# A change to a kernel

A Trainium2 kernel in Tile. Each change is traced through the code before it is run; then its result is given, and at the end why.

## The inputs

From the reference program:

~~~python
D_MODEL = 1024
BATCH = 1
SEQ = 256
DEPTH = 2
GRID_W = 64
CTX_LEN = 256
HEAD_DIM = 64
A_HEADS = 4
A_VDIM = 2 * HEAD_DIM
A_WIDTH = A_HEADS * A_VDIM
B_HEADS = 8
B_KV_HEADS = 2
B_REP = B_HEADS // B_KV_HEADS
B_WIDTH = B_HEADS * HEAD_DIM
A_Q_COLS = A_HEADS * 2 * HEAD_DIM
A_K_COLS = A_HEADS * 2 * HEAD_DIM
A_V_COLS = A_WIDTH
B_Q_COLS = B_HEADS * HEAD_DIM
B_K_COLS = B_KV_HEADS * HEAD_DIM
B_V_COLS = B_KV_HEADS * HEAD_DIM
IN_COLS = A_Q_COLS + A_K_COLS + A_V_COLS + B_Q_COLS + B_K_COLS + B_V_COLS
IN_SPLITS = (A_Q_COLS,
             A_Q_COLS + A_K_COLS,
             A_Q_COLS + A_K_COLS + A_V_COLS,
             A_Q_COLS + A_K_COLS + A_V_COLS + B_Q_COLS,
             A_Q_COLS + A_K_COLS + A_V_COLS + B_Q_COLS + B_K_COLS)
MIX_WIDTH = A_WIDTH + B_WIDTH
CONV_WIDTH = 3
MLP_HIDDEN = 4 * D_MODEL
ROPE_THETA = 10000.0
ROPE_FREQS = HEAD_DIM // 4
Q_BLOCK = 128
N_EVEN = (DEPTH + 1) // 2
N_ODD = DEPTH // 2
N_MOD = 6
EPS = 1e-6
DEPTH_2 = 1
def setup_inputs(seed=0):
    out = dict(first_inputs(seed))
    for name, value in second_inputs(seed + 1).items():
        if name != "x":
            out[name + "_2"] = value
    return out
def setup_inputs(seed=0):
    import zlib
    import numpy as np
    out = dict(_drawn_inputs(seed))
    spreads = {}
    factors = {'diff_lambda': 8.0,
     'diff_subln_g': 8.0,
     'q_norm_g': 8.0,
     'k_norm_g': 8.0,
     'conv_b': 8.0,
     'moba_q_gain_2': 5.832,
     'moba_k_gain_2': 4.59,
     'ffn_norm_g_2': 8.0,
     'peer_w_q_2': 3.982,
     'peer_sub_keys_2': 3.956,
     'peer_u_2': 4.364,
     'peer_v_2': 3.966}
    for name, (base, spread) in spreads.items():
        noise = np.random.default_rng([zlib.crc32(name.encode()), seed]).standard_normal(out[name].shape)
        drawn = base * np.exp(spread * noise) if base else spread * noise
        out[name] = __import__('jax').numpy.asarray(drawn.astype(out[name].dtype))
    for name, factor in factors.items():
        out[name] = (out[name] * factor).astype(out[name].dtype)
    return out
~~~

## The kernel

This version passes the check below. Parts that the changes do not touch are left out, as marked.

~~~python
import math
from contextlib import ExitStack, contextmanager
import numpy as np
import concourse.bass as bass
import concourse.tile as tile
from concourse import mybir
F32 = mybir.dt.float32
F32R = mybir.dt.float32r
BF16 = mybir.dt.bfloat16
I32 = mybir.dt.int32
U32 = mybir.dt.uint32
AF = mybir.ActivationFunctionType
OP = mybir.AluOpType
AX = mybir.AxisListType
PSUM = bass.MemoryType.PSUM
DRAM = bass.MemoryType.DRAM
D = 1024
KD = 8
S = 256
NT = 2
HID = 4096
ALPHA = float(4 ** 0.25)
EPS = 1e-6
NEG = -1e30
GRID_W = 64
LAM_INIT = 0.8 - 0.6 * math.exp(0.0)
RECT = ((0, 1, 16), (1, 2, 8), (2, 4, 5), (4, 8, 3), (8, 16, 1))
NCAND = sum((b - a) * w for a, b, w in RECT)
TL = 384
CD = 448
VG = D - CD
AHEAD = 6
LEAD = 10
NV = (2, 2)
FROM = 132
HOT, LAG = 8, 4
ROWS = 7
ORDERED = tuple(getattr(mybir.EngineType, e) for e in ("Activation", "DVE", "PE", "Pool"))
ENG0 = ("vs", "ss")
ENG1 = ("vs", "vv")
def shape_constants():
    f = np.float32
    t = np.arange(S)
    inv = (f(10000.0) ** (-np.arange(16, dtype=f) / f(16))).astype(f)
    ang = np.stack([t // GRID_W, t % GRID_W], -1).astype(f)[:, :, None] * inv
    c, s = np.cos(ang).astype(f), np.sin(ang).astype(f)
    rope_c = np.stack([c, c], 2).reshape(S, 64)
    rope_s = np.stack([-s, s], 2).reshape(S, 64)
    inv = (f(10000.0) ** (-np.arange(32, dtype=f) / f(32))).astype(f)
    ang = t.astype(f)[:, None] * inv[None]
    c, s = np.cos(ang).astype(f), np.sin(ang).astype(f)
    rot_c = np.concatenate([c, c], 1)
    rot_s = np.concatenate([-s, s], 1)
    tabs = np.stack([rope_c, rope_s, rot_c, rot_s], 1).reshape(2, 128, 4, 64)
    lg = np.log1p(-np.exp2(-5.0 - np.arange(8)))
    i = np.arange(128)
    rel = i[None, :] - i[:, None]
    tt = np.arange(S)[:, None]
    dec = np.stack([np.exp(tt * lg), 0.125 * np.exp(-tt * lg)], 1).reshape(2, 128, 2, 8).astype(f)
    causal = (rel >= 0).astype(f)
    m = np.arange(TL)
    dist = 255 - m
    n = np.maximum(dist, 0)
    nf = np.maximum(n, 1).astype(f)
    large = 16 + (np.log(nf / f(16)).astype(f) / f(math.log(2048 / 16)) * f(16)).astype(np.int32)
    buck = np.where(n < 16, n, np.minimum(large, 31))
    oh = np.zeros((33, TL), f)
    oh[buck, m] = 1.0
    oh[:, dist < 0] = 0.0
    oh[32, dist < 0] = 1.0
    ident = np.eye(128, dtype=f)
    iota = np.broadcast_to(np.arange(128, dtype=f), (128, 128)).copy()
    sel = np.zeros((4, 32, 2), f)
    sel[:, 0, 0] = sel[:, 1, 1] = 1.0
    return {"k_sel": sel.reshape(128, 2), "k_tabs": np.ascontiguousarray(tabs.astype(f)), "k_dec": dec, "k_causal": causal, "k_oh": oh, "k_ident": ident,
            "k_iota": iota}
class Net:
    def __init__(self, tc, ins, out, dbg):
        self.tc, self.nc, self.i, self.out, self.dbg = tc, tc.nc, ins, out, dbg
        self.bg = []
        self.n, self.pace, self.credit = 0, 1.0, 0.0
        self.rows, self.mod, self.gate = {}, {}, {}
    def name(self, p):
        self.n += 1
        return f"{p}{self.n}"
    def dump(self, key, ap):
        if self.dbg and key in self.dbg:
            self.nc.sync.dma_start(self.dbg[key], ap)
    def tick(self):
        self.credit += self.pace
        while self.credit >= 1.0:
            self.credit -= 1.0
            if self.bg and next(self.bg[0], 0) is None:
                self.bg.pop(0)
    def finish(self, g):
        for _ in g:
            pass
        if g in self.bg:
            self.bg.remove(g)
    def mm3(self, ps, a, b, ak, bk, start, stop):
        nc = self.nc
        nc.tensor.matmul(ps, ak(a[0]), bk(b[0]), start=start, stop=False, skip_group_check=True)
        nc.tensor.matmul(ps, ak(a[0]), bk(b[1]), start=False, stop=False, skip_group_check=True)
        self.last = nc.tensor.matmul(ps, ak(a[1]), bk(b[0]), start=False, stop=stop, skip_group_check=True)
    def slab(self, src, k0, c0, w=512, pool=None, aside=False):
        nc = self.nc
        self.tick()
        raw = self.raw.tile([128, 2, 512], F32, name="raw")
        nc.sync.dma_start(raw[:, :, :w], src[k0 * 128:(k0 + 2) * 128, c0:c0 + w].rearrange("(k p) n -> p k n", p=128))
        pool = pool or self.wsp
        hi = pool.tile([128, 2, 512], F32R, name="whi")
        lo = pool.tile([128, 2, 512], F32R, name="wlo")
        nc.scalar.activation(hi[:, :, :w], raw[:, :, :w], AF.Copy)
        (nc.gpsimd if aside else nc.vector).tensor_tensor(lo[:, :, :w], raw[:, :, :w], hi[:, :, :w].bitcast(F32),
                                                          op=OP.subtract)
        return hi, lo
    def split(self, full, hi, lo):
        self.nc.scalar.activation(hi, full, AF.Copy)
        return self.nc.vector.tensor_tensor(lo, full, hi.bitcast(F32), op=OP.subtract)
    def acc(self):
        return self.ps.tile([128, 512], F32, name="acc", bufs=4)
    def wk(self):
        return self.ps.tile([128, 512], F32, name="wk", bufs=4)
    def rsqrt(self, x, n):
        nc = self.nc
        p = self.sm
        t = p.tile([128, 16], I32, name="rs_i")
        y = p.tile([128, 16], F32, name="rs_y", bufs=8)
        z = p.tile([128, 16], F32, name="rs_z")
        nc.vector.tensor_scalar(t[:, :n], x.bitcast(I32), 1, None, op0=OP.arith_shift_right)
        nc.vector.tensor_scalar(y[:, :n].bitcast(I32), t[:, :n], -1.0, float(0x5f3759df), op0=OP.mult, op1=OP.add)
        for _ in range(3):
            nc.vector.tensor_tensor(z[:, :n], y[:, :n], y[:, :n], op=OP.mult)
            nc.vector.scalar_tensor_tensor(z[:, :n], z[:, :n], -0.5, x, op0=OP.mult, op1=OP.mult)
            nc.vector.scalar_tensor_tensor(y[:, :n], z[:, :n], 1.5, y[:, :n], op0=OP.add, op1=OP.mult)
        return y[:, :n]
    def rsqrt_of_sum(self, ss):
        nc = self.nc
        v = self.sm.tile([128, 1], F32, name="rv_v")
        nc.vector.tensor_scalar(v, ss, 1.0 / D, EPS, op0=OP.mult, op1=OP.add)
        y = self.sm.tile([128, 1], F32, name="rv_y")
        z = self.sm.tile([128, 1], F32, name="rv_z")
        q = self.sm.tile([128, 1], F32, name="rv_q")
        nc.scalar.activation(q, ss, AF.Sqrt, bias=self.eps, scale=1.0 / D)
        nc.vector.reciprocal(y, q)
        nc.vector.tensor_tensor(z, y, y, op=OP.mult)
        nc.vector.scalar_tensor_tensor(z, z, -0.5, v, op0=OP.mult, op1=OP.mult)
        o = self.sm.tile([128, 1], F32, name="rv_o", bufs=6)
        nc.vector.scalar_tensor_tensor(o, z, 1.5, y, op0=OP.add, op1=OP.mult)
        return o
    def rms(self, src):
        nc = self.nc
        j = self.wd.tile([128, D], BF16, name="junk", bufs=1)
        ss = self.sm.tile([128, 1], F32, name="rms_s")
        nc.scalar.activation(j, src, AF.Square, accum_out=ss)
        return self.rsqrt_of_sum(ss)
    def transpose_in(self, src, t, hT, A=None, B=None, kd=KD):
        nc = self.nc
        sl = slice(t * 128, (t + 1) * 128)
        for g in range(kd // 4):
            ks = slice(g * 4, g * 4 + 4)
            pair = isinstance(hT, tuple)
            full = self.wd.tile([128, 4, 128], F32, name="full", bufs=3) if pair else hT[:, ks, sl]
            p = self.wk()
            for k in range(4):
                nc.tensor.transpose(p[:, k * 128:(k + 1) * 128], src[:, (g * 4 + k) * 128:(g * 4 + k + 1) * 128],
                                    self.ident)
            if A is None:
                nc.vector.tensor_copy(full, p.rearrange("p (k n) -> p k n", k=4))
            else:
                for k in range(4):
                    kk = g * 4 + k
                    pk = p[:, k * 128:(k + 1) * 128]
                    if k % 2:
                        nc.scalar.activation(full[:, k, :], pk, AF.Identity, scale=A[:, kk:kk + 1],
                                             bias=0.0 if B is None else B[:, kk:kk + 1])
                    elif B is None:
                        ins = nc.vector.tensor_scalar(full[:, k, :], pk, A[:, kk:kk + 1], None, op0=OP.mult)
                    else:
                        nc.vector.tensor_scalar(full[:, k, :], pk, A[:, kk:kk + 1], B[:, kk:kk + 1],
                                                op0=OP.mult, op1=OP.add)
            if pair:
                ins = self.split(full, hT[0][:, ks, sl], hT[1][:, ks, sl])
        return ins
    def hT(self):
        return tuple(self.hp.tile([128, KD, S], F32R, name="hT", bufs=4) for _ in range(2))
    def x8(self, shape, dt=F32):
        return self.xp.tile(shape, dt, name="x8", bufs=3)
    def bcast(self, src, off, n=D, name="gb", pool=None, bufs=2):
        g = (pool or self.wd).tile([128, n], F32, name=name, bufs=bufs)
        self.nc.gpsimd.dma_start(g, bass.AP(tensor=src.tensor, offset=src.offset + off, ap=[[0, 128], [1, n]]))
        return g
    def lin_T(self, src, c0, n, acts, k=KD, skew=(), last=None, aside=()):
        for c in range(0, n, 512):
            w = min(512, n - c)
            slabs = {}
            for p0 in range(0, len(acts), 2):
                pair = acts[p0:p0 + 2]
                ps = [self.acc() for _ in pair]
                for k0 in range(0, k, 2):
                    if k0 not in slabs:
                        slabs[k0] = self.slab(src, k0, c0 + c, w, last if c + 512 >= n else None, c // 512 in aside)
                order = [(k0, x) for k0 in range(0, k, 2) for x in range(len(pair))]
                if c // 512 in skew:
                    order.sort(key=lambda o: o[1])
                for k0, x in order:
                    h, t = pair[x]
                    s = slice(t * 128, (t + 1) * 128)
                    for m in range(2):
# ... lines 210 to 214 left out
    def lin_F(self, hT, src, c0, first=False):
        if first:
            for (h, t), c, ps in self.lin_T(src, c0, 512, [(hT, 0), (hT, 1)], skew=(0,), aside=(0,)):
                o = self.wd.tile([128, 512], F32, name="mr", bufs=2)
# ... lines 219 to 235 left out
    def ada(self, l, g):
# ... lines 237 to 239 left out
        b = self.adp.tile([128, 512], F32, name="adab", bufs=1)
# ... lines 241 to 248 left out
        for n in range(2 * KD + 1):
            if n < 2 * KD:
                k, f = divmod(n, 2)
                raw[n] = self.adp.tile([128, 1024], F32, name="adaw", bufs=2)
# ... lines 253 to 263 left out
        rows = self.adp.tile([128, 512], F32, name="adar", bufs=2)
# ... lines 265 to 267 left out
        if g:
            gt = self.dr.tile([D], F32, name=f"gate{l}{g}")
# ... lines 270 to 274 left out
    def ada_fm(self, rows, name):
        nc = self.nc
        p = self.wk()
        for c in range(4):
            nc.tensor.transpose(p[:, c * 128:(c + 1) * 128], rows[:, c * 128:(c + 1) * 128], self.ident)
        t = self.cp.tile([128, 2, 16], F32, name=name)
        pv = p.rearrange("p (c j m) -> p m j c", c=4, j=4)
        for m in range(2):
            nc.vector.tensor_copy(t[:, m, :].rearrange("p (j c) -> p j c", j=4), pv[:, m, :, :])
        return t
    def add_norm(self, t, ps, gate):
        nc = self.nc
        r = self.wd.tile([128, D], F32, name="resid", bufs=2)
        sm = self.sm.tile([128, 2], F32, name="ln_s")
# ... lines 289 to 293 left out
        nm = self.sm.tile([128, 1], F32, name="ln_m")
        nc.vector.scalar_tensor_tensor(nm, sm[:, 0:1], sm[:, 1:2], self.rD, op0=OP.add, op1=OP.mult)
        j = self.wd.tile([128, D], BF16, name="junk", bufs=1)
        ss = self.sm.tile([128, 1], F32, name="ln_q")
        nc.scalar.activation(j, r, AF.Square, bias=nm, accum_out=ss)
        rs = self.rsqrt_of_sum(ss)
        nc.vector.tensor_scalar(r, r, nm, rs, op0=OP.add, op1=OP.mult)
        return r
    def affine_x(self, t, r, g, b):
        nc = self.nc
        nc.vector.tensor_tensor(self.X[:, t, :], r, g, op=OP.mult)
        nc.vector.tensor_tensor(self.X[:, t, :], self.X[:, t, :], b, op=OP.add)
    def affine_fm(self, gcol, bcol, sc, sh, name):
        nc = self.nc
        A = self.cp.tile([128, 8], F32, name=name + "A")
        B = self.cp.tile([128, 8], F32, name=name + "B")
        nc.vector.scalar_tensor_tensor(A, sc, 1.0, gcol, op0=OP.add, op1=OP.mult)
        nc.vector.scalar_tensor_tensor(B, sc, 1.0, bcol, op0=OP.add, op1=OP.mult)
        nc.vector.tensor_tensor(B, B, sh, op=OP.add)
        return A, B
    def mlp(self, l, hT, done, vectors):
# ... lines 315 to 317 left out
        def up(j):
            hid = self.x8([128, 2, 4, S], F32R)
            hids[j] = (hid[:, 0], hid[:, 1])
            for bs, ts, ps in self.lin_F(hT, w1, j * 512, first=(j == 0)):
                r = self.wd.tile([128, 512], F32, name="mr", bufs=2).rearrange("p (n t) -> p n t", n=ps.shape[1])
                nc.scalar.activation(r, ps, AF.Relu)
                nc.vector.tensor_tensor(r, r, r, op=OP.mult)
                self.split(r, hids[j][0][:, bs, ts], hids[j][1][:, bs, ts])
# ... lines 326 to 344 left out
        with self.tc.tile_pool(name=f"wx{l}", bufs=4, reuse_waits="tile") as wx:
# ... lines 346 to 352 left out
def staggered(n, first, second, lag):
    held = {}
    for k in range(n + lag):
        if k < n:
            held[k] = first(k)
        if k >= lag:
            second(k - lag, held.pop(k - lag))
def rope_apply(net, z, nh, cosT, sinT, dst, halfview, rstd=None):
    nc = net.nc
    n = nh * 64
    t1 = net.wa.tile([128, 512], F32, name="rp1", bufs=1)
    t2 = net.wa.tile([128, 512], F32, name="rp2", bufs=1)
# ... lines 365 to 383 left out
def head_rms(net, z, nh, scale=None):
    nc = net.nc
    n = nh * 64
    j = net.wa.tile([128, 512], F32, name="rp1", bufs=1)
    nc.scalar.activation(j[:, :n], z, AF.Square, scale=1.0 if scale is None else scale)
    ss = net.sm.tile([128, 8], F32, name="hss")
    nc.vector.tensor_reduce(ss[:, :nh], j[:, :n].rearrange("p (h d) -> p h d", h=nh), axis=AX.X, op=OP.add)
    nc.vector.tensor_scalar(ss[:, :nh], ss[:, :nh], 1.0 / 64, EPS, op0=OP.mult, op1=OP.add)
    r = net.rsqrt(ss[:, :nh], nh)
    if scale is not None:
        nc.vector.tensor_scalar(r, r, scale, None, op0=OP.mult)
    return r
def trans4(net, src, dst, n=4):
    nc = net.nc
    p = net.wk()
    for k in range(n):
        nc.tensor.transpose(p[:, k * 128:(k + 1) * 128], src[:, k * 128:(k + 1) * 128], net.ident)
    nc.scalar.activation(dst, p[:, :n * 128].rearrange("p (k t) -> p k t", k=n), AF.Copy)
def softmax_rows(net, sc, e):
    nc = net.nc
    m = net.sm.tile([128, 1], F32, name="smx")
    nc.vector.tensor_reduce(m, sc, axis=AX.X, op=OP.max, negate=True)
    ss = net.sm.tile([128, 1], F32, name="sms")
    nc.scalar.activation(e, sc, AF.Exp, bias=m, accum_out=ss)
    r = net.sm.tile([128, 1], F32, name="smr")
    nc.vector.reciprocal(r, ss)
    return r
def start(net, hL, hC):
    nc, tc, i = net.nc, net.tc, net.i
    w = i["attn_w_in"][0]
    m00 = net.cp.tile([128, 2, KD, 2], F32, name="m00")
    acts = [(hC, 0), (hC, 1), (hL, 0), (hL, 1)]
    ps = [net.acc() for _ in acts]
    with tc.tile_pool(name="start", bufs=1, reuse_waits="tile") as st:
        bias = st.tile([128, 2, KD], F32, name="bias")
        nc.sync.dma_start(bias, i["k_b00"])
        sel = st.tile([128, 2], F32, name="sel")
# ... lines 421 to 423 left out
        def modulation(k):
            a = st.tile([128, KD, 2, 128], F32, name="a00", bufs=3)
# ... lines 426 to 435 left out
            r = st.tile([128, 2, 128], F32, name="r00", bufs=2)
# ... lines 437 to 446 left out
        def products(k, _):
            for j, (h, t) in enumerate(acts):
                s = slice(t * 128, (t + 1) * 128)
                net.mm3(ps[j], h, sl[k], lambda q: q[:, k, s], lambda b: b[:, k % 2, :], k == 0, k == KD - 1)
        staggered(KD, modulation, products, 1)
    return list(zip(acts, ps))
def first_attention(net, hL, hC, kps):
    nc, tc, i = net.nc, net.tc, net.i
    w = i["attn_w_in"][0]
    with tc.tile_pool(name="at", bufs=1, reuse_waits="tile") as ap:
        net.wa = ap
        qA = net.wd.tile([128, 4, S], F32, name="gb", bufs=2)
        kA = net.x8([128, 4, 512])
        qB = net.wd.tile([128, 4, S], F32, name="gb", bufs=2)
        kB = ap.tile([128, 2, 512], F32, name="kB")
        vA = net.x8([128, 4, 512])
        vB = ap.tile([128, 4, 128], F32, name="vB")
# ... lines 464 to 467 left out
        lv = ap.tile([128, 4, 64], F32, name="lv")
        nc.gpsimd.dma_start(lv, bass.AP(tensor=i["diff_lambda"].tensor, offset=i["diff_lambda"].offset,
                                        ap=[[0, 128], [64, 4], [1, 64]]))
        lj = ap.tile([128, 64], F32, name="lj")
        ls = ap.tile([128, 2], F32, name="ls")
# ... lines 473 to 477 left out
        nlam = ap.tile([128, 1], F32, name="nlam")
# ... lines 479 to 481 left out
        gt = ap.tile([128, NT, 6, 64], F32, name="gt")
# ... lines 483 to 493 left out
        def key_tile(h, t):
            return (2 if h is hL else 0) + t
        def qk_chunk(acts, dstq):
            for (h, t), ps in acts:
                o = net.wa.tile([128, 512], F32, name="qk_o", bufs=2)
                if h is hL:
                    rope_apply(net, ps, 8, *((net.tabs[:, t, 0, :], net.tabs[:, t, 1, :]) if dstq is kA else
                                        (gt[:, t, 4, :], gt[:, t, 5, :])), o, (2, 16))
                else:
                    nc.scalar.activation(o, ps, AF.Copy)
                kt = key_tile(h, t) if dstq is kA else t
                trans4(net, o, dstq[:, :, kt * 128:(kt + 1) * 128])
# ... lines 506 to 508 left out
        def a_weights(t):
            s = slice(t * 128, (t + 1) * 128)
            ps = {}
            def scores(h):
                e = net.wd.tile([128, 2, 512], F32, name="resid", bufs=2)
# ... lines 514 to 519 left out
                nr = net.sm.tile([128, 1], F32, name="nr")
# ... lines 521 to 524 left out
            def turn(h, e):
                net.tick()
                ps[h] = ap.tile([128, 4, 128], F32, name="pT", bufs=4)
                trans4(net, e[:, 0, :], ps[h])
            staggered(4, scores, turn, 1)
            return ps
        def a_out(t, ps):
# ... lines 532 to 537 left out
            j = ap.tile([128, 512], F32, name="rp1", bufs=1)
            nc.scalar.activation(j, o_ps, AF.Square)
            ss = net.sm.tile([128, 8], F32, name="hss")
            nc.vector.tensor_reduce(ss[:, :4], j.rearrange("p (h d) -> p h d", h=4), axis=AX.X, op=OP.add)
            nc.vector.tensor_scalar(ss[:, :4], ss[:, :4], 1.0 / 128, EPS, op0=OP.mult, op1=OP.add)
            rs = net.rsqrt(ss[:, :4], 4)
            o = ap.tile([128, 512], F32, name="qk_o", bufs=2)
            ov = o.rearrange("p (h d) -> p h d", h=4)
# ... lines 546 to 548 left out
            f = ap.tile([128, 4, 128], F32, name="pT", bufs=4)
# ... lines 550 to 556 left out
        for (h, t), c, ps in net.lin_T(w, 2048, 256, ctx + lat):
            kt = key_tile(h, t)
            rs = head_rms(net, ps[:, 0:128], 2)
            o = net.wa.tile([128, 128], F32, name="bk_o", bufs=2)
# ... lines 561 to 568 left out
            od = net.wa.tile([128, 2, 2, 64], F32, name="bk_d", bufs=2)
# ... lines 570 to 572 left out
        for (h, t), c, ps in net.lin_T(w, 1536, 512, lat):
            rs = head_rms(net, ps, 8)
            o = net.wa.tile([128, 512], F32, name="qk_o", bufs=2)
# ... lines 576 to 579 left out
        def b_scores(n):
            t, h = divmod(n, 8)
            net.tick()
            r = slice(64 * (h % 2), 64 * (h % 2) + 64)
            if h % 2 == 0:
                e_b[0] = net.wd.tile([128, 2, 512], F32, name="resid", bufs=2)
            e = e_b[0][:, h % 2, :]
            sc = net.wk()
            nc.tensor.matmul(sc, qB[r, h // 2, t * 128:(t + 1) * 128], kB[r, h // 4, :], start=True, stop=True)
            rr = softmax_rows(net, sc, e)
            nc.vector.tensor_scalar(e, e, rr, None, op0=OP.mult)
            return e
        def b_out(n, e):
# ... lines 593 to 596 left out
            pT = ap.tile([128, 4, 128], F32, name="pT", bufs=4)
# ... lines 598 to 603 left out
            if h == 7:
                s = slice(t * 128, (t + 1) * 128)
                f = ap.tile([128, 4, 128], F32, name="pT", bufs=4)
# ... lines 607 to 610 left out
def conv_mix(net, hT, vec, yT):
# ... lines 612 to 615 left out
    with tc.tile_pool(name="cv", bufs=1, reuse_waits="tile") as cp:
        for half in range(2):
            gc = cp.tile([128, 4, S], F32, name="gc", bufs=2)
            up = cp.tile([128, 4, S + 2], F32, name="up", bufs=2)
            y = cp.tile([128, 4, S], F32, name="cy", bufs=2)
# ... lines 621 to 636 left out
def second_mixer(net, hT, rs, done):
# ... lines 638 to 640 left out
    with tc.tile_pool(name="m2", bufs=1, reuse_waits="tile") as mp:
# ... lines 642 to 648 left out
        for a in range(2):
            for (h, t), c, ps in net.lin_T(w, 512 * a, 512, act, skew=(0,) if a == 0 else (), aside=(0,) if a == 0 else ()):
                o = mp.tile([128, 512], F32, name="qk_o", bufs=2)
                dr = net.sm.tile([128, 8], F32, name="dr")
# ... lines 653 to 658 left out
        def r_scores(h):
            r = slice(64 * (h % 2), 64 * (h % 2) + 64)
            sp = net.wk()
            nc.tensor.matmul(sp[:, 0:256], qk[r, 1, h // 2, 0:128], qk[r, 0, h // 2, :], start=True, stop=True)
            nc.tensor.matmul(sp[:, 256:384], qk[r, 1, h // 2, 128:256], qk[r, 0, h // 2, 128:256],
                             start=True, stop=True)
            p = mp.tile([128, 3, 128], F32, name="rp", bufs=2)
            nc.vector.tensor_tensor(p[:, 0::2, :], sp[:, 0:384].rearrange("p (a b) -> p a b", a=3)[:, 0::2, :],
                                    net.causal[:, None, :].to_broadcast([128, 2, 128]), op=OP.mult)
            nc.scalar.activation(p[:, 1, :], sp[:, 128:256], AF.Copy)
            return p
        def r_out(h, p):
# ... lines 671 to 680 left out
            for t in range(NT):
                mv = net.sm.tile([128, 4, 2], F32, name="gn_m")
                for k in range(4):
                    st = net.sm.tile([128, 6], F32, name="gn_s")
                    nc.vector.bn_stats(st, o_ps[t][:, k * 128:(k + 1) * 128])
                    nc.vector.bn_aggr(mv[:, k, :], st)
                ve = net.sm.tile([128, 4], F32, name="gn_v")
# ... lines 688 to 694 left out
        mqk = mp.tile([128, 2, 4, S], F32, name="mqk")
        mv_ = mp.tile([128, NT, 512], F32, name="mvv")
        for a, g in ((0, gq), (1, gk)):
            for (h, t), c, ps in net.lin_T(w, 3072 + 512 * a, 512, act):
                hr = head_rms(net, ps, 8, rs[:, t:t + 1])
                o = mp.tile([128, 512], F32, name="qk_o", bufs=2)
# ... lines 701 to 706 left out
            nc.scalar.activation(mv_[:, t, :], ps, AF.Copy, scale=rs[:, t:t + 1])
        aT = net.hp.tile([128, 2, 4, S], F32R, name="hT", bufs=4)
        aT = (aT[:, 0], aT[:, 1])
        o_m, b_m = [net.acc() for _ in range(NT)], {}
        def m_scores(k):
            h, t = divmod(k, NT)
            n = (t + 1) * 128
            r = slice(64 * (h % 2), 64 * (h % 2) + 64)
            if t == 0:
                b_m[0] = mp.tile([128, 256], F32, name="bias", bufs=3)
                nc.gpsimd.dma_start(b_m[0], bass.AP(tensor=net.scr.tensor, offset=net.scr.offset + h * 128 * TL + 127,
                                                    ap=[[TL - 1, 128], [1, 256]]))
            sc = net.wk()
            nc.tensor.matmul(sc[:, :n], mqk[r, 0, h // 2, t * 128:(t + 1) * 128], mqk[r, 1, h // 2, :n],
                             start=True, stop=True)
            e = mp.tile([128, 256], F32, name="sme", bufs=4)[:, :n]
            nc.vector.tensor_tensor(e, sc[:, :n], b_m[0][:, 256 - n:256], op=OP.add)
            rr = softmax_rows(net, e, e)
            nc.vector.tensor_scalar(e, e, rr, None, op0=OP.mult)
            return e
        def m_out(k, e):
            h, t = divmod(k, NT)
            r = slice(64 * (h % 2), 64 * (h % 2) + 64)
            pT = mp.tile([128, 4, 128], F32, name="pT", bufs=2)
            trans4(net, e, pT[:, :t + 1, :], t + 1)
            for kt in range(t + 1):
                nc.tensor.matmul(o_m[t][r, (h // 2) * 128:(h // 2 + 1) * 128], mv_[:, kt, h * 64:h * 64 + 64],
                                 pT[:, kt, :], start=(kt == 0), stop=(kt == t), tile_position=(0, 64 * (h % 2)),
                                 skip_group_check=True)
        staggered(16, m_scores, m_out, 2)
        for t in range(NT):
            f = mp.tile([128, 4, 128], F32, name="pT", bufs=2)
            nc.vector.tensor_copy(f, o_m[t].rearrange("p (k t) -> p k t", k=4))
            s = slice(t * 128, (t + 1) * 128)
            net.split(f, aT[0][:, :, s], aT[1][:, :, s])
        for (h, t), c, ps in net.lin_T(w, 2048, 1024, act):
            s = slice(c * 512, (c + 1) * 512)
            g = mp.tile([128, 512], F32, name="qk_o", bufs=2)
            nc.scalar.activation(g, ps, AF.Silu, scale=rs[:, t:t + 1])
            nc.vector.tensor_tensor(ro[:, t, s], ro[:, t, s], g, op=OP.mult)
        m = [net.wd.tile([128, D], F32, name="gb", bufs=2) for _ in range(NT)]
        sg = [net.wd.tile([128, D], F32, name="resid", bufs=2) for _ in range(NT)]
        for (h, t), c, ps in net.lin_T(w, 5632, 1024, act):
            nc.scalar.activation(sg[t][:, c * 512:(c + 1) * 512], ps, AF.Sigmoid,
                                 scale=rs[:, t:t + 1])
        for (h, t), c, ps in net.lin_T(i["moba_w_branch_2"][0], 0, 1024, [(aT, 0), (aT, 1)], k=4):
            s = slice(c * 512, (c + 1) * 512)
            nc.vector.tensor_tensor(m[t][:, s], ps, sg[t][:, s], op=OP.mult)
        sg = [net.wd.tile([128, D], F32, name="resid", bufs=2) for _ in range(NT)]
        for (h, t), c, ps in net.lin_T(w, 4608, 1024, act):
            nc.scalar.activation(sg[t][:, c * 512:(c + 1) * 512], ps, AF.Sigmoid,
                                 scale=rs[:, t:t + 1])
        rT = net.hT()
        for t in range(NT):
            net.transpose_in(ro[:, t, :], t, rT)
        mT = net.hT()
        for (h, t), c, ps in net.lin_T(i["ret_w_branch_2"][0], 0, 1024, [(rT, 0), (rT, 1)], skew=(0, 1)):
            s = slice(c * 512, (c + 1) * 512)
            nc.vector.tensor_tensor(sg[t][:, s], ps, sg[t][:, s], op=OP.mult)
            nc.vector.tensor_tensor(m[t][:, s], m[t][:, s], sg[t][:, s], op=OP.add)
            if c == 1:
                net.transpose_in(m[t], t, mT)
        for (h, t), c, ps in net.lin_T(i["w_out_2"][0], 0, 1024, [(mT, 0), (mT, 1)], skew=(0, 1)):
            s = slice(c * 512, (c + 1) * 512)
            nc.vector.tensor_tensor(net.X[:, t, s], ps, net.X[:, t, s], op=OP.add)
            if c == 1:
                done(t)
def peer_keys(net, hT, rs, dst, then):
    nc, tc, i = net.nc, net.tc, net.i
    w = i["peer_w_q_2"][0]
    with tc.tile_pool(name="pk", bufs=1, reuse_waits="tile") as kp:
        subT = kp.tile([128, 16, 128], F32, name="subT")
        nc.gpsimd.dma_start(subT, i["k_subT"])
        for c in range(4):
            qf = kp.tile([128, 4, S], F32, name="qf", bufs=2)
            sl = []
            for k0 in range(0, KD, 2):
                sl.append(net.raw.tile([128, 2, 512], F32, name="raw"))
                nc.sync.dma_start(sl[-1], w[k0 * 128:(k0 + 2) * 128, c * 512:(c + 1) * 512].rearrange(
                    "(k p) n -> p k n", p=128))
            if c == 0:
                for t in range(NT):
                    s = slice(t * 128, (t + 1) * 128)
                    ps = net.acc()
                    for k in range(KD):
                        nc.tensor.matmul(ps, hT[:, k, s], sl[k // 2][:, k % 2, :], start=(k == 0), stop=(k == KD - 1))
                    o = net.wd.tile([128, 512], F32, name="mr", bufs=2)
                    nc.scalar.activation(o, ps, AF.Copy)
                    trans4(net, o, qf[:, :, s])
            else:
                for n in range(4):
                    ps = net.wk()[:, :S]
                    for k in range(KD):
                        nc.tensor.matmul(ps, sl[k // 2][:, k % 2, n * 128:(n + 1) * 128], hT[:, k, :],
                                         start=(k == 0), stop=(k == KD - 1))
                    nc.scalar.activation(qf[:, n, :], ps, AF.Copy)
            for t in range(NT):
                p = net.wk()
                for n in range(4):
                    nc.tensor.matmul(p[:, n * 128:(n + 1) * 128], qf[:, n, t * 128:(t + 1) * 128],
                                     subT[:, c * 4 + n, :], start=True, stop=True)
                nc.scalar.activation(dst[t][:, c * 4:c * 4 + 4, :], p.rearrange("p (n k) -> p n k", n=4), AF.Copy,
                                     scale=rs[:, t:t + 1])
            then(c)
def top16(net, sp, src, n, name, v, f, scale):
    nc = net.nc
    ix = sp.tile([128, 16], U32, name=name + "i")
    s2 = sp.tile([128, 128], F32, name="ts", bufs=2)
    nc.vector.max(v[:, 0:8], src)
    nc.vector.max_index(ix[:, 0:8], v[:, 0:8], src)
    yield
    nc.vector.match_replace(s2[:, :n], v[:, 0:8], src, -3e38)
    nc.vector.max(v[:, 8:16], s2[:, :n])
    yield
    nc.vector.max_index(ix[:, 8:16], v[:, 8:16], s2[:, :n])
    nc.scalar.activation(f, ix, AF.Copy, scale=scale)
@contextmanager
def in_order(tc):
    traced = tc.nc.cur_bb.bb.instructions
    n = len(traced)
    yield
    last = {}
    for x in traced[n:]:
        e = x.engine
        if e not in ORDERED:
            continue
        if e in last:
            tc.add_manual_dep(x, last[e].name, mybir.DependencyInfo(
                mybir.DependencyClass.NoSync, mybir.DependencyReason.DATA), reason="in order")
        last[e] = x
class Peer:
    def __init__(self, net, s, h2, pools):
        self.net, self.s, self.h2 = net, s, h2
        self.sp, self.rp = pools("route", 2), pools("rows", 1)
        sp = self.sp
        self.e = [sp.tile([128, 128], I32, name=f"e{t}", bufs=1) for t in range(NT)]
        self.ef = [sp.tile([128, 128], F32, name=f"ef{t}", bufs=1) for t in range(NT)]
        self.w = [sp.tile([128, 128], F32, name=f"w{t}", bufs=1) for t in range(NT)]
        self.iota = sp.tile([128, 128], F32, name="iota", bufs=1)
        net.nc.gpsimd.dma_start(self.iota, net.i["k_iota"])
        self.todo = []
        self.line, self.full, self.turns, self.count, self.masks = [], [], 0, 0, None
        self.gate, self.buf, self.sum = {}, None, [None, None]
        self.acc = None
    def route(self, t, h):
        net, sp, s = self.net, self.sp, self.s
        nc = net.nc
        o16 = slice(h * 16, h * 16 + 16)
        one = sp.tile([128, 2, 16], F32, name="one")
        two = sp.tile([128, 2, 16], F32, name="two")
        both = sp.tile([128, 2, NCAND], F32, name="both")
        cs, ci = both[:, 0, :], both[:, 1, :]
        yield from top16(net, sp, s[t][:, 2 * h, :], 128, "t1", one[:, 0, :], one[:, 1, :], 128.0)
        yield from top16(net, sp, s[t][:, 2 * h + 1, :], 128, "t2", two[:, 0, :], two[:, 1, :], 1.0)
        yield
        o = 0
        for a, b, wd in RECT:
            n = (b - a) * wd
            nc.vector.tensor_tensor(both[:, :, o:o + n].rearrange("p m (a b) -> p m a b", b=wd),
                                    one[:, :, a:b, None].to_broadcast([128, 2, b - a, wd]),
                                    two[:, :, None, :wd].to_broadcast([128, 2, b - a, wd]), op=OP.add)
            o += n
        yield
        v = sp.tile([128, 16], F32, name="v")
        pos = sp.tile([128, 16], F32, name="pos")
        yield from top16(net, sp, cs, NCAND, "t3", v, pos, -128.0)
        ef = self.ef[t][:, o16]
        j = sp.tile([128, 16, NCAND], F32, name="ej", bufs=1)
        for k in range(16):
            nc.scalar.activation(j[:, k, :], self.iota[:, :NCAND], AF.Square, scale=128.0, bias=pos[:, k:k + 1])
            if k % 8 == 7:
                yield
        nc.gpsimd.tensor_tensor(j, ci[:, None, :].to_broadcast([128, 16, NCAND]), j, op=OP.subtract)
        nm = sp.tile([128, 1], F32, name="nm")
        nc.scalar.activation(nm, v[:, 0:1], AF.Copy, scale=-1.0)
        g = sp.tile([128, 16], F32, name="g")
        ss = sp.tile([128, 1], F32, name="gsum")
        nc.scalar.activation(g, v, AF.Exp, bias=nm, accum_out=ss)
        yield
        yield
        nc.vector.tensor_reduce(ef, j, axis=AX.X, op=OP.max)
        nc.vector.tensor_copy(self.e[t][:, o16], ef)
        nc.vector.reciprocal(ss, ss)
        self.gate[t, h] = g, ss
    def row(self):
        self.turns += 1
        return self.rp.tile([128, D], F32, name=f"rows{self.turns % ROWS}")
    def gather(self, t, n):
        u = self.row()
        self.net.nc.gpsimd.indirect_dma_start(out=u, out_offset=None, in_=self.net.i["peer_u_2"][0],
                                              in_offset=bass.IndirectOffsetOnAxis(ap=self.e[t][:, n:n + 1], axis=0))
        return u
    def fetch(self):
        t, n = self.todo.pop(0)
        v = self.row()[:, :VG]
        self.net.nc.gpsimd.indirect_dma_start(out=v, out_offset=None, in_=self.net.i["k_vg"],
                                              in_offset=bass.IndirectOffsetOnAxis(ap=self.e[t][:, n:n + 1], axis=0))
        return t, self.w[t][:, n:n + 1], v
    def use(self, t, w, v, vector=False):
        net = self.net
        nc = net.nc
        if vector:
            if self.sum[t] is None:
                if self.buf is None:
                    self.buf = net.x8([128, NT, D])
                self.sum[t] = self.buf[:, t, :VG]
                nc.vector.tensor_scalar(self.sum[t], v, w, None, op0=OP.mult)
            else:
                nc.vector.scalar_tensor_tensor(self.sum[t], v, w, self.sum[t], op0=OP.mult, op1=OP.add)
            return
        dg = self.dp.tile([128, 128], F32, name="diag", bufs=3)
        nc.scalar.activation(dg, net.ident, AF.Copy, scale=w)
        first = self.acc[t][1] is None
        if first:
            self.acc[t][1] = net.acc()
        for ps, lo, hi in ((self.acc[t][0][:, CD:], 0, 512 - CD), (self.acc[t][1], 512 - CD, VG)):
            if lo < hi:
                nc.tensor.matmul(ps, dg, v[:, lo:hi], start=first, stop=False, skip_group_check=True)
    def turn(self, t):
        net, sp = self.net, self.sp
        nc = net.nc
        i1 = sp.tile([128, 128], I32, name="i1", bufs=1)
        nc.vector.tensor_scalar(i1, self.e[t], 7, None, op0=OP.arith_shift_right)
        x = sp.tile([128, 2, 128], F32, name="i12", bufs=1)
        nc.vector.tensor_copy(x[:, 0, :], i1)
        nc.vector.scalar_tensor_tensor(x[:, 1, :], x[:, 0, :], -128.0, self.ef[t], op0=OP.mult, op1=OP.add)
        p = net.wk()
        for k, src in enumerate((x[:, 0, :], x[:, 1, :], self.w[t])):
            nc.tensor.transpose(p[:, k * 128:(k + 1) * 128], src, net.ident)
        self.col = sp.tile([128, 3, 128], F32, name="col", bufs=1)
        nc.vector.tensor_copy(self.col, p[:, :384].rearrange("p (k t) -> p k t", k=3))
        self.neg = sp.tile([128, 2, 128], F32, name="neg", bufs=1)
        nc.scalar.activation(self.neg, p[:, :256].rearrange("p (k t) -> p k t", k=2), AF.Copy, scale=-1.0)
    def hot(self, out, c, n, w, engine):
        nc = self.net.nc
        if engine in "vg":
            if w is None:
                (nc.vector if engine == "v" else nc.gpsimd).tensor_scalar(out, self.iota, self.col[:, c, n:n + 1], None, op0=OP.is_equal)
            else:
                nc.vector.tensor_scalar(out, self.iota, self.col[:, c, n:n + 1], w, op0=OP.is_equal, op1=OP.mult)
            return
        nc.scalar.activation(out, self.iota, AF.Square, bias=self.neg[:, c, n:n + 1])
        nc.scalar.activation(out, out, AF.Relu, scale=-1.0, bias=1.0)
        if w is not None:
            nc.scalar.activation(out, out, AF.Copy, scale=w)
    def step(self, t, n=None, engines=None):
        net = self.net
        nc = net.nc
        if n is not None:
            if self.masks is None:
                self.masks = net.x8([128, HOT, 2, 128])
            a, b = (self.masks[:, self.count % HOT, j, :] for j in range(2))
            self.count += 1
            e = engines[n % len(engines)]
            self.hot(a, 0, n, self.col[:, 2, n:n + 1], e[0])
            self.hot(b, 1, n, None, e[1])
            self.line.append((n, a, b))
        while self.line and (n is None or len(self.line) > LAG):
            m, a, b = self.line.pop(0)
            k = m % 4
            if k == 0:
                self.p = net.wk()
            nc.tensor.matmul(self.p[:, k * 128:(k + 1) * 128], a, b, start=True, stop=True)
            if k == 3:
                self.full.append((m, self.p))
        while self.full and (n is None or n - self.full[0][0] >= 2 * LAG):
            m, p = self.full.pop(0)
            nc.scalar.activation(self.W[t][:, :, m - 3:m + 1].rearrange("p e t -> p t e"),
                                 p.rearrange("p (t e) -> p t e", t=4), AF.Copy)
    def load(self, p):
        v = self.row()[:, :2 * CD].rearrange("p (m d) -> p m d", m=2)
        self.net.nc.sync.dma_start(v, self.net.i["k_vd"][p])
        return v
    def dense(self, p, v, t):
        for m in range(2):
            self.net.nc.tensor.matmul(self.acc[t][0][:, :CD], self.W[t][:, 2 * p + m, :], v[:, m, :],
                                      start=(p == 0 and m == 0), stop=(p == 63 and m == 1), skip_group_check=True)
    def run(self, W):
        net = self.net
        nc = net.nc
        self.W, N = W, 2 * 128
        self.acc = [[net.acc(), None] for _ in range(NT)]
        routes = [self.route(n // 8, n % 8) for n in range(1, 16)]
        u, a, held, late, done = {}, {}, [], [], 0
        for n in range(-AHEAD, N + 3):
            m = n + AHEAD
            if m < N:
                u[m] = self.gather(m // 128, m % 128)
                t, h = m // 128, m % 128 // 16
                nv = NV[t]
                if self.todo and (m % 16 + 1) * nv // 16 > m % 16 * nv // 16:
                    held.append((n + AHEAD + 1, self.fetch()))
            if 0 <= n < N:
                t, k = n // 128, n % 16
                if k == 0:
                    a[n // 16] = self.sp.tile([128, 16], F32, name="a")
                x = u.pop(n)
                nc.vector.scalar_tensor_tensor(x, x, 1.0, self.h2[:, t, :], op0=OP.mult, op1=OP.mult,
                                               accum_out=a[n // 16][:, k:k + 1])
                if k == 15:
                    h = n % 128 // 16
                    w = self.w[t][:, h * 16:h * 16 + 16]
                    nc.scalar.activation(w, a.pop(n // 16), AF.Gelu)
                    late.append((n + 2, t, h, w))
            while late and late[0][0] <= n:
                _, t, h, w = late.pop(0)
                g, rs = self.gate[t, h]
                nc.vector.scalar_tensor_tensor(w, w, rs, g, op0=OP.mult, op1=OP.mult)
                self.todo += [(t, h * 16 + k) for k in range(16)]
                if (t, h) == (0, 7):
                    self.turn(0)
            while held and held[0][0] <= n:
                self.use(*held.pop(0)[1])
            k = n + 16 - LEAD
            if 0 <= k // 16 < 15 and k >= 0:
                next(routes[k // 16], None)
                if k % 16 == 15:
                    for _ in routes[k // 16]:
                        pass
            if n > FROM:
                to = min(128, (n - FROM) * 128 // (N - FROM))
                while done < to:
                    self.step(0, done, ENG0)
                    done += 1
        while held:
            self.use(*held.pop(0)[1])
        while done < 128:
            self.step(0, done, ENG0)
            done += 1
        self.step(0)
        self.turn(1)
        v = {}
        for n in range(128):
            if n % 4 == 0 and len(held) < 3 and n < 112:
                held.append(self.fetch())
            self.step(1, n, ENG1)
            if n % 4 == 3 and (len(held) > 2 or n > 112) and held:
                self.use(*held.pop(0))
            if n >= 112 and n % 4 == 0:
                p = len(v)
                v[p] = self.load(p)
# ... lines 1048 to 1075 left out
def build(tc, ins, out, dbg=None):
# ... lines 1077 to 1079 left out
    with ExitStack() as es:
        def pools(st, reuse="pool"):
            return lambda name, bufs=1, **k: st.enter_context(tc.tile_pool(name=name, bufs=bufs, reuse_waits=reuse, **k))
        P = pools(es)
# ... lines 1084 to 1088 left out
        net.ident = P("ident").tile([128, 128], F32, name="ident")
# ... lines 1090 to 1093 left out
        net.X = net.xp.tile([128, NT, D], F32, name="X")
        net.cT = cp.tile([128, KD, 32], F32, name="cT")
        craw = cp.tile([128, KD, 2], F32, name="craw")
        nc.sync.dma_start(craw, i["k_c"])
        nc.gpsimd.memset(net.cT, 0.0)
        warm = cp.tile([128, 1], F32, name="warm")
# ... lines 1100 to 1103 left out
        net.rD = cp.tile([128, 1], F32, name="rD")
        nc.vector.memset(net.rD, -1.0 / D)
        net.eps = cp.tile([128, 1], F32, name="eps")
        nc.vector.memset(net.eps, EPS)
        vec = cp.tile([128, 112], F32, name="vec")
# ... lines 1109 to 1112 left out
        with ExitStack() as e1:
# ... lines 1114 to 1116 left out
            net.adp = e3.enter_context(tc.tile_pool(name="adaw", bufs=1))
# ... lines 1118 to 1120 left out
            net.tabs = cp.tile([128, NT, 4, 64], F32, name="tabs")
            nc.gpsimd.dma_start(net.tabs, i["k_tabs"].rearrange("t p a d -> p t a d"))
            net.decay = cp.tile([128, NT, 2, 8], F32, name="decay")
            nc.gpsimd.dma_start(net.decay, i["k_dec"].rearrange("t p a h -> p t a h"))
            net.causal = cp.tile([128, 128], F32, name="causal")
# ... lines 1126 to 1130 left out
            net.scr = net.dr.tile([8, 128, TL], F32, name="scr")
            with tc.tile_pool(name="rel", bufs=1, reuse_waits="tile") as rp:
                rb = rp.tile([33, 8], F32, name="rb")
                nc.vector.memset(rb, NEG)
                nc.gpsimd.dma_start(rb[0:32, :], i["rel_bias_2"])
                oh = rp.tile([33, TL], F32, name="oh")
# ... lines 1137 to 1139 left out
                bt = rp.tile([8, TL], F32, name="bt")
                nc.scalar.activation(bt, p[0:8, :TL], AF.Copy)
                row = net.dr.tile([8, TL], F32, name="row")
# ... lines 1143 to 1149 left out
                def vectors():
                    box["gate"] = net.bcast(net.gate[l, k + 1], 0, name="gate", bufs=1)
                    box["g"] = net.bcast(i["ln_g"], (2 * l + k) * D)
                    box["b"] = net.bcast(i["ln_b"], (2 * l + k) * D)
# ... lines 1154 to 1167 left out
            def out_proj(src, yT, done, vectors, bufs):
                got = {}
                vectors()
                with tc.tile_pool(name="wo", bufs=bufs, reuse_waits="tile") as wo:
                    for (h, t), c, ps in net.lin_T(src, 0, 1024, [(yT, 0), (yT, 1)], skew=(0, 1), last=wo):
                        got.setdefault(t, []).append(ps)
                        if c == 1:
                            done(t, got[t])
            m01, m02 = net.mod[0, 1], net.mod[0, 2]
            A, B = net.affine_fm(gcol(0, 0), bcol(0, 0), m02[:, 0, 0:8], m01[:, 0, 8:16], "af0")
# ... lines 1178 to 1182 left out
            def AB1():
                if not af1:
                    net.finish(g10)
                    m10 = net.mod[1, 0]
                    af1.append(net.affine_fm(gcol(0, 1), bcol(0, 1), m10[:, 0, 8:16], m10[:, 0, 0:8], "af1"))
                return af1[0]
# ... lines 1189 to 1196 left out
            A, B = net.affine_fm(gcol(1, 0), bcol(1, 0), m12[:, 0, 0:8], m11[:, 0, 8:16], "af2")
# ... lines 1198 to 1201 left out
            rs = net.sm.tile([128, NT], F32, name="rs_in", bufs=1)
            def scale1(t):
                nc.vector.tensor_copy(rs[:, t:t + 1], net.rms(net.X[:, t, :]))
            A2 = cp.tile([128, 8], F32, name="af3A")
            B2 = cp.tile([128, 8], F32, name="af3B")
# ... lines 1207 to 1212 left out
            rs2 = net.sm.tile([128, NT], F32, name="rs_peer", bufs=1)
            def done2(t):
                net.dump(f"x5_{t}", net.X[:, t, :])
                if t == 0:
                    tail["T"] = net.hp.tile([128, KD, S], F32, name="hT", bufs=4)
# ... lines 1218 to 1231 left out
        with tc.tile_pool(name="work2", bufs=2, reuse_waits="tile") as net.wd:
# ... lines 1233 to 1235 left out
        W = [wp.tile([128, 128, 128], F32, name=f"W{t}") for t in range(NT)]
# ... lines 1237 to 1239 left out
_INS = ['x', 'ada_w', 'ada_b', 'attn_w_in', 'attn_w_out', 'diff_lambda', 'diff_subln_g', 'q_norm_g', 'k_norm_g',
# ... lines 1241 to 1258 left out
def kernel(**inputs):
# ... lines 1260 to 1263 left out
    for n, a in arrays(inputs).items():
        ins[f"in_{n}"] = a
        aps[n] = nc.dram_tensor(f"in_{n}", a.shape, mybir.dt.from_np(a.dtype), kind="ExternalInput").ap()
    out = nc.dram_tensor("out_0_dram", (1, S, D), F32, kind="ExternalOutput").ap()
# ... lines 1268 to 1272 left out
~~~

## The check

Each version is built for the chip and then run in the instruction-level simulator with its race detector on. The run must end, and the outputs must be finite and agree with the reference within bounds. A version can fail by a data race, a semaphore race, a deadlock, NaN or inf, wrong values, a read of memory that it has not written, or a refusal by the build. The simulator fills memory that was never written with NaN and refuses most reads of bytes that still belong to an earlier tile. Tile gives a tile its slot at its first write; tiles of one tag take their slots in the order in which the code first writes them, while other ready work may be reordered; a deadlock over slots is found when the kernel is built.

## Change 1, to the kernel above

~~~diff
--- before.py
+++ after.py
@@ -30,13 +30,13 @@
 CD = 448
 VG = D - CD
 AHEAD = 6
-LEAD = 10
+LEAD = 12
 NV = (2, 2)
 FROM = 132
 HOT, LAG = 8, 4
 ROWS = 7
 ORDERED = tuple(getattr(mybir.EngineType, e) for e in ("Activation", "DVE", "PE", "Pool"))
-ENG0 = ("vs", "ss")
+ENG0 = ("vs", "vs")
 ENG1 = ("vs", "vv")
 def shape_constants():
     f = np.float32
@@ -874,7 +874,7 @@
         j = sp.tile([128, 16, NCAND], F32, name="ej", bufs=1)
         for k in range(16):
             nc.scalar.activation(j[:, k, :], self.iota[:, :NCAND], AF.Square, scale=128.0, bias=pos[:, k:k + 1])
-            if k % 8 == 7:
+            if k % 4 == 3:
                 yield
         nc.gpsimd.tensor_tensor(j, ci[:, None, :].to_broadcast([128, 16, NCAND]), j, op=OP.subtract)
         nm = sp.tile([128, 1], F32, name="nm")
~~~

### Trace

1. The hunks, in order.
 - `LEAD = 10` becomes 12. It is used in `run` at `k = n + 16 - LEAD`, which times the `next(routes[k // 16], None)` calls; tags touched are those of the route pool (`one`, `two`, `both`, `v`, `pos`, `ej`, `g`, `ts` among them) and `self.e[t]`, `self.ef[t]`.
 - `ENG0`'s second entry changes from `"ss"` to `"vs"`, used by `step(0, done, ENG0)`: for odd n, mask `a` moves from ScalarE to VectorE.
 - In `route`, the yield inside the `ej` loop comes at k = 3, 7, 11, 15 instead of 7, 15: four yields for two.

2. Yields per route, by hand. `top16` yields twice, so the first two calls give 4. The bare `yield` after them makes 5, the one after the RECT loop 6, the third `top16` 8. The `ej` loop now gives 4, total 12 (before: 2, total 10). Two bare yields follow `accum_out=ss`, total 14 (before 12). The final part runs on the 15th `next`.

3. Calls available: k % 16 runs 0 to 15, so each route gets 16 `next` calls, and at k % 16 == 15 `for _ in routes[k // 16]: pass` drains it. The 15th call, at k % 16 = 14, writes `ef`, `self.e` and `self.gate[t, h]`. Sixteen suffices.

4. Is `self.e` written before the gathers that read it? Now k = n + 4. Route index r (covering head slot r+1) finishes at k = 16r + 14, so n = 16r + 10. The gather for m = n + 6 reads slot r+1 first at m = 16(r+1), so n = 16r + 10. Same trip. Order within the trip: the gather `u[m] = self.gather(...)` comes at the top, and the `next(routes...)` call near the bottom. At n = 16r + 10 the gather of m = 16r + 16 is therefore traced before `nc.vector.tensor_copy(self.e[t][:, o16], ef)`.

5. Check that with the former values: k = n + 6, total 12 yields, final part on the 13th call, k % 16 = 12, n = 16r + 6. That is four trips before the gather at n = 16r + 10, in order. The new values move the finish by two for the yields and by two for LEAD, four trips in all, landing in the same trip but after the gather.

6. Recheck the count of `next` calls: the first call at k % 16 = 0 runs up to the first yield; call j stops at yield j; with 14 yields, call 15 runs to the end, k % 16 = 14. For r = 0, k = 14 gives n = 10; AHEAD = 6 gives m = 16, t = 0, h = 1, column 16. `routes = [self.route(n // 8, n % 8) for n in range(1, 16)]`, so routes[0] is (0, 1), whose `o16` is 16:32. Column 16 of `self.e[0]` is the one read. The guard `0 <= k // 16 < 15 and k >= 0` holds, and the first trip is n = -4, inside the range beginning at -6, so no earlier call is lost or added.

7. What does that gather read? `self.e` is `sp.tile([128, 128], I32, name=f"e{t}", bufs=1)`; the only printed writer is the `tensor_copy` in `route`. Head (0, 0) is not in `routes`; its route runs elsewhere, in lines left out, and by its code writes only 0:16. Column 16 is unwritten when the indirect DMA is traced. Tile derives dependencies from trace order, so the later copy gets a write-after-read edge behind the gather. No reordering can put the write first. The simulator fills unwritten memory with NaN, so the index is such a word: a read of memory never written, and an index out of bounds.

8. Might an unseen part of the constructor fill `self.e`? `__init__` is printed whole and memsets none. For r = 7 the same slip meets `self.e[1]` column 0, also never written.

9. The remaining places. The `hot` path with `"v"` issues `tensor_scalar` with `self.iota`, `self.col` and `w`, two [P,1] fp32 scalars of one dtype, as the Trainium skill's VectorE page asks; the even n already take it. Its `out` is the same `masks` slice, and `count % HOT` is unchanged, so slot reuse stands. `in_order` edges follow trace order, so they add no backward edge.

10. The gate: `late` reads `self.gate[t, h]` at n + 2 after k == 15, long after n = 16r + 10. That part closes.

11. Ranking: the gather of column 16 before its write is certain on every schedule, at n = 10, the first slot handover. Nothing earlier is altered. The forecast is a refusal of a read of never-written memory.

Verdict before the run: it reads memory that it has not written, or goes out of bounds (chance of passing: 4 in 100).

### Result

The version read memory that it had not written, or went out of bounds.

~~~text
RuntimeError: Attempt to read data for sbuf tensor e0_9277 (id: 1583) accessed memory that's potentially conflicting with
  - pT_8257 (line 738, 
~~~

## Trying a fix

Steps 4, 6 and 7 found it: column 16 of `self.e[0]`, gathered at n = 10 before its copy. `e0_9277` is that index tile, and `pT_8257` (line 738; the message is cut there) earlier owned the still unwritten bytes. Dropping one closing yield keeps all three hunks.

~~~diff
--- before.py
+++ after.py
@@ -884,5 +884,4 @@
         nc.scalar.activation(g, v, AF.Exp, bias=nm, accum_out=ss)
         yield
-        yield
         nc.vector.tensor_reduce(ef, j, axis=AX.X, op=OP.max)
         nc.vector.tensor_copy(self.e[t][:, o16], ef)
~~~

Thirteen yields put the final part on call 14, at k % 16 = 13 and n = 16r + 9, one trip before the gather at 16r + 10, for every r, r = 7 with `self.e[1]` included. The margin is one trip, but trace order suffices. Slots of `g` are rewritten at 16r + 40, after their reader at 16r + 33. A slot cycle through the in-order edges is the remaining risk; none shows, since the copy waits only on earlier Pool work. Chance of passing: 91 in 100.

The patched version passed the check.

The run confirms the order cure: the patched version passed with all three hunks kept, though no run tested a hunk alone, and it was not run on a chip. The patch adds no manual edge; it gives up one trip of pause before `tensor_reduce`, and with the copy traced first Tile orders the gather behind it. In the forecast, "the copy waits only on earlier Pool work" is false: it reads `ef`, which the VectorE `tensor_reduce` writes. Where `in_order` is entered stands in left-out lines, so the forecast's words on its edges rest on them.

## Why change 1 failed

The deciding rule is traced program order, from the code: a write that the code issues after a read cannot supply that read, because the dependency Tile derives puts the write behind it. The former schedule protected these lines: with 12 yields and `LEAD = 10` a route finished at n = 16r + 6, four trips before its gather. It is inferred, not run, that a chip would take whatever words lie in those bytes as row indices and gather wrong rows.

The trace in hindsight. Steps 4 to 7 decided it. Step 7's conclusion "so the index is such a word" is false, though the NaN fill itself is given by the check: the message says the bytes potentially conflict with a `pT` tile, so the read was refused on ownership, and the printed part of the message reports no index out of bounds. Step 11's "Nothing earlier is altered" is too broad: the `next` calls before n = 10 also move by two trips, though the pass of the patched version, which keeps `LEAD = 12`, shows no other fault there. Step 7's remark that head (0, 0) is routed elsewhere rested on left-out lines, though the (0, 1) count does not need it. The pass with the `ENG0` change kept agrees with step 9, which cleared the mask change.

To carry over. When yields are added to a generator that is advanced once per loop trip, or its lead is changed, compute the trip of its final write and compare it with the first reading trip, including which call stands first within a shared trip.
